# A change to a kernel

A Trainium2 kernel in raw Bass. Each change is traced through the code before it is run; then its result is given, and at the end why.

## The inputs

From the reference program:

~~~python
D_MODEL = 1024
BATCH = 1
SEQ = 256
DEPTH = 1
PLE_DIM = 256
GMLP_WIDTH = 1024
GMLP_GROUPS = 8
GMLP_CHUNK = 128
MOBA_HEADS = 8
MOBA_HEAD_DIM = 128
MOBA_WIDTH = MOBA_HEADS * MOBA_HEAD_DIM
MOBA_BLOCK = 256
MOBA_TOPK = 3
MOBA_QCHUNK = 32
REL_BUCKETS = 32
REL_MAX_DISTANCE = 1024
PEER_HEADS = 8
PEER_N_KEYS = 128
PEER_N_EXPERTS = PEER_N_KEYS * PEER_N_KEYS
PEER_TOPK = 16
PEER_KEY_DIM = 256
PEER_KEY_HALF = PEER_KEY_DIM // 2
PEER_TOK_CHUNK = 128
IN_WIDTHS = (GMLP_WIDTH, GMLP_WIDTH, MOBA_WIDTH, MOBA_WIDTH, MOBA_WIDTH, D_MODEL, D_MODEL)
IN_TOTAL = sum(IN_WIDTHS)
LN_EPS = 1e-5
NEG_INF = -1e30
_first_inputs = first_inputs
_narrow_inputs = first_inputs
DEPTH_2 = 2
N_MIXERS = 3
HEAD_DIM = 64
N_HEADS = D_MODEL // HEAD_DIM
D_FF = 4 * D_MODEL
ROPE_THETA = 10000.0
NORM_EPS = 1e-6
NEG_INF_2 = -1e30
NSA_KV_GROUPS = 4
NSA_CMP_LEN = 32
NSA_CMP_STRIDE = 16
NSA_CMP_HIDDEN = 4 * HEAD_DIM
NSA_SEL_LEN = 64
NSA_TOP_N = 16
NSA_WINDOW = 512
NSA_SEL_QBLOCK = 32
def setup_inputs(seed=0):
    out = dict(first_inputs(seed))
    for name, value in second_inputs(seed + 1).items():
        if name != "x":
            out[name + "_2"] = value
    for name, value in third_inputs(seed + 2).items():
        if name != "x":
            out[name + "_3"] = value
    return out
def setup_inputs(seed=0):
    import zlib
    import numpy as np
    out = dict(_drawn_inputs(seed))
    spreads = {}
    factors = {'norm_g_2': 8.0,
     'nsa_cmp_pos_2': 6.475,
     'fox_b_f_2': 3.433,
     'c_3': 3.462,
     'ada_w_3': 3.309,
     'ada_b_3': 8.0,
     'norm1_w_3': 8.0,
     'norm2_w_3': 8.0,
     'final_norm_w_3': 7.536,
     'm_w_in_3': 7.485,
     'm_i_bias_3': 24.396,
     'm_f_bias_3': 8.0,
     'm_conv_w_3': 8.0,
     'm_conv_b_3': 64.0,
     'm_norm_w_3': 8.0,
     'm_w_out_3': 7.55,
     'h_w_in_3': 6.355,
     'h_norm_w_3': 64.0,
     'h_w_out_3': 6.298,
     'ffn_w_gate_3': 6.019,
     'ffn_w_up_3': 5.619,
     'ffn_w_down_3': 5.657,
     'moe_router_3': 8.0,
     'moe_w_gate_3': 8.0,
     'moe_w_up_3': 7.524,
     'moe_w_down_3': 7.494}
    for name, (base, spread) in spreads.items():
        noise = np.random.default_rng([zlib.crc32(name.encode()), seed]).standard_normal(out[name].shape)
        drawn = base * np.exp(spread * noise) if base else spread * noise
        out[name] = jnp.asarray(drawn.astype(out[name].dtype))
    for name, factor in factors.items():
        out[name] = (out[name] * factor).astype(out[name].dtype)
    return out
~~~

## The kernel

This version passes the check below. Parts that the changes do not touch are left out, as marked.

~~~python
import math
from contextlib import ExitStack, contextmanager
import concourse.bass as bass
import numpy as np
from concourse import mybir
F32 = mybir.dt.float32
F32R = mybir.dt.float32r
BF16 = mybir.dt.bfloat16
U32 = mybir.dt.uint32
ALU = mybir.AluOpType
ACT = mybir.ActivationFunctionType
AX = mybir.AxisListType
P = 128
TOKENS = 256
TT = TOKENS // P
# ... lines 16 to 25 left out
HEADS_A, HEADS_B, HEADS_C = 8, 16, 8
# ... lines 27 to 31 left out
SLOTS = EXPERTS + EXTRA
# ... lines 33 to 35 left out
KEPT = 16
SPAN = 16
GROUP = 8
# ... lines 39 to 46 left out
ROWS_ON_PE = (SEARCH_CHUNKS + SPREAD_CHUNKS).count("a")
LATE_ROWS = [n for n, kind in enumerate(FORWARD_CHUNKS) if kind == "a"]
ROW_TILES = 6
BAND = 32
# ... lines 51 to 191 left out
def spread(ap, axis, n):
    shape = list(ap.shape)
    return ap.unsqueeze(axis).broadcast_to(shape[:axis] + [n] + shape[axis:])
# ... lines 195 to 201 left out
class Stream:
# ... lines 203 to 213 left out
    def slot(self, c):
        return self.ring[:, c % RING, :]
    def feed_quarters(self, sp, early):
        self.early = early + [self.loaded[0]]
        for q, landed in enumerate(self.early):
            o = slice(q * D, q * D + D)
            sp.dma_start(self.slot(0)[:, o], self.dram[0, :, o]).then_inc(landed, 16)
# ... lines 221 to 223 left out
    def feed(self, sp, n):
        end = min(self.taken + n + RING - 1, len(self.widths))
        while self.asked < end:
# ... lines 227 to 232 left out
            if c >= RING and turns >= 2 and not any(c - RING <= r < c + turns * RING for r in self.rows):
                with sp.Fori(0, turns) as i:
                    for s in range(RING):
                        sp.wait_ge(self.used, i * RING + (self.freed_before(c + s - RING) + 1))
                        src = self.dram[bass.ds(i * RING + (c + s), 1), :, 0:w].rearrange("a p n -> (a p) n")
                        sp.dma_start(self.slot(c + s)[:, 0:w], src).then_inc(self.loaded[(c + s) % RING], 16)
                self.asked += turns * RING
            else:
# ... lines 241 to 244 left out
                sp.dma_start(self.slot(c)[:, 0:w], self.dram[c, :, 0:w]).then_inc(self.loaded[c % RING], 16)
# ... lines 246 to 254 left out
class Parts:
    SLOTS = 4
    def __init__(self, stream, kinds, hi, lo, high_ready, split, block_used):
        self.stream, self.hi, self.lo = stream, hi, lo
        self.high_ready, self.split, self.block_used = high_ready, split, block_used
# ... lines 260 to 267 left out
    def place(self, buf, b):
        return buf[:, b % self.SLOTS, :].rearrange("p (k n) -> p k n", k=DK if self.blocks[b][1] == "t" else 2)
    def high(self, act, end):
        for b in range(self.n_high, min(end, len(self.blocks))):
# ... lines 272 to 277 left out
            act.activation(self.place(self.hi, b), self.raw(b), ACT.Copy).then_inc(self.high_ready, 1)
            self.n_high = b + 1
    def low(self, dve, end):
        for b in range(self.n_low, min(end, len(self.blocks))):
            dve.wait_ge(self.high_ready, b + 1)
            dve.tensor_tensor(self.place(self.lo, b), self.raw(b), self.place(self.hi, b), ALU.subtract).then_inc(self.split, 1)
            self.n_low = b + 1
    def take(self, pe):
# ... lines 286 to 291 left out
        pe.wait_ge(self.split, b + 1)
# ... lines 293 to 302 left out
def build(nc, d, widths, offsets):
    ctx = ExitStack()
    with ctx:
# ... lines 306 to 309 left out
        def sbuf(name, shape, dt=F32, mem=ctx):
            return mem.enter_context(buffer(name, shape, dt))
# ... lines 312 to 334 left out
        ps = ctx.enter_context(nc.psum_tensor("ps", [P, 8, WIDE], F32))
# ... lines 336 to 350 left out
        def product_t(pe, rhs, blocks, at, ready, freed, banks=4):
# ... lines 352 to 365 left out
        def product_n(pe, lhsT, at, ready, freed, tiles=TT, k_tiles=DK):
# ... lines 367 to 391 left out
        def parts_t(pe, weights, x_parts, at, ready, freed, x_ready=None):
# ... lines 393 to 409 left out
        def parts_n(pe, weights, x_parts, at, ready, freed, x_ready=None, halfway=None):
# ... lines 411 to 431 left out
        def bank_n(at, n=WIDE):
            return ps[:, 4 + 2 * (at % 2):6 + 2 * (at % 2), 0:n]
        ALL_T = [(n * P, P) for n in range(4)]
        def keep_warm(pe, n, bank):
            columns = ones[:].bitcast(BF16)
            for _ in range(n):
                pe.matmul(ps[:, bank, :], columns[:, 0:P], columns, start=True, stop=True, skip_group_check=True)
# ... lines 439 to 509 left out
        class PreNorm:
            SIGNALS = ("x_inverted", "x_scaled", "x_turned", "x_turned_read", "x_act_hi", "x_part_hi", "x_part_ready")
            def __init__(self, gain, x_parts, sems, mem, bias=None, xhat=None, whole=True):
                self.gain, self.parts, self.whole = gain, x_parts, whole
                self.bias = (lambda b: 0.0) if bias is None else bias
                self.inverted, self.scaled, self.turned, self.turned_read, self.act_hi, self.part_hi, self.ready = sems
# ... lines 516 to 518 left out
            def scale(self, dve):
                dve.reciprocal(rstd[:], x_root[:]).then_inc(self.inverted, 1)
                dve.wait_ge(self.inverted, 1)
                for t in range(TT):
                    dve.tensor_scalar(self.xhat[:, t, :], x[:, t, :], rstd[:, t:t + 1], None, ALU.mult).then_inc(self.scaled, 1)
            def turn(self, pe):
                keep_warm(pe, 7, 0)
                for t in range(TT):
                    pe.wait_ge(self.scaled, t + 1)
# ... lines 528 to 540 left out
            def split(self, dve):
                for b in range(DK):
                    if not self.whole:
                        dve.wait_ge(self.act_hi, b + 1)
                        dve.scalar_tensor_tensor(self.parts[1][:, b, :], self.turned_block(b), self.gain(b), self.parts[0][:, b, :],
                                                 ALU.mult, ALU.subtract).then_inc(self.ready, 1)
                        continue
                    dve.wait_ge(self.turned_read, b + 1)
                    if b % 2:
                        split_block(dve, hT, self.parts, b, self.part_hi, self.ready, b // 2)
                    else:
                        dve.wait_ge(self.act_hi, b // 2 + 1)
                        dve.tensor_tensor(self.parts[1][:, b, :], hT[:, b, :], self.parts[0][:, b, :],
                                          ALU.subtract).then_inc(self.ready, 1)
        with signals("x_loaded", "pool_step") as (x_loaded, pool_step), nc.Block() as block:
# ... lines 556 to 563 left out
            def _(pool):
# ... lines 565 to 574 left out
                for g in range(P // BAND):
                    pool.affine_select(out=band_row[:], in_=band_row[:], compare_op=ALU.not_equal, fill=1.0, base=-g * BAND,
                                       pattern=[[-1, BAND]], channel_multiplier=1).then_inc(pool_step, 1)
# ... lines 578 to 583 left out
        def mixers(mem):
            x_parts = token_parts(mem)
            uT, qT, kT = (sbuf(n, [P, DK, TOKENS], mem=mem) for n in ("uT", "qT", "kT"))
# ... lines 587 to 656 left out
            with signals("rel_loaded", "mixed", "mixed_read", "gated") as (rel_loaded, mixed, mixed_read, gated), \
# ... lines 658 to 673 left out
                def _(dve):
                    for g in range(8):
# ... lines 676 to 678 left out
                        dve.tensor_tensor(gate[:, g % 2, :].rearrange("p (t n) -> p t n", t=TT),
                                          ps[:, g % 4, 0:TOKENS].rearrange("p (t n) -> p t n", t=TT),
                                          spread(b_s[:, g, :], 1, TT), ALU.add).then_inc(mixed_read, 1)
# ... lines 682 to 833 left out
        class Attention:
# ... lines 835 to 846 left out
            def products(self, pe, fill=lambda pe, place: None):
                n, prob, prob_t = self.n, self.prob, self.prob_t
                for i in range(-1, n + 2):
                    if i + 1 < n:
                        if i >= 0:
                            pe.wait_ge(self.scores_read, i + 1)
                        self.scores(pe, i + 1).then_inc(self.scored, 1)
# ... lines 854 to 873 left out
            def softmax(self, dve):
                n, prob, top, total, part = self.n, self.prob, self.top, self.total, self.part
                step = Chain(dve, self.dve_step)
                for i in range(n + 1):
                    if i < n:
                        dve.wait_ge(self.scored, i + 1)
# ... lines 880 to 953 left out
        def feed_forward(kind, tiles, act_func, x_parts, gates=1, starts=True, stops=True, scale_by=None, work=None,
# ... lines 955 to 966 left out
            with signals("up_ready", "acted", "scaled_ready", "full_ready", "high_ready", "hidden_ready", "down_done",
# ... lines 968 to 1015 left out
                def _(pe):
                    def up(j, i=None):
# ... lines 1018 to 1021 left out
                        for g in range(gates):
                            out = ps[:, up_bank(j, g), :]
                            for k in range(DK):
# ... lines 1025 to 1031 left out
                                last = pe.matmul(out[:, 0:TOKENS], lo[:, o:o + P], x_hi[:, k, :], start=False, stop=(k == DK - 1),
                                                 skip_group_check=True)
                        last.then_inc(up_ready, 1)
                    def down(j, i=None):
# ... lines 1036 to 1038 left out
                        for t in range(TT):
                            tokens = slice(t * P, t * P + P)
                            for c in range(2):
# ... lines 1042 to 1047 left out
                                pe.matmul(out, hidden_hi[:, j % 2, tokens], lo[:, o:o + WIDE], start=False, stop=False,
                                          skip_group_check=True)
# ... lines 1050 to 1054 left out
                    def sum_rows(which):
                        pe.wait_ge(stream.row_used, which[-1] + 1)
                        for r in which:
                            band, n = r % 4 * BAND, ROWS_ON_PE + r
# ... lines 1059 to 1110 left out
                def _(dve):
# ... lines 1112 to 1118 left out
                    def step(j, i=None):
# ... lines 1120 to 1128 left out
                        elif kind == "peer":
                            group = (j + EARLY) // GROUP
                            slot = group % (KEPT // GROUP)
                            if j % GROUP == 0:
                                dve.wait_ge(gates_loaded[slot], 16 * (group // (KEPT // GROUP)))
# ... lines 1134 to 1176 left out
        def peer(mem):
# ... lines 1178 to 1184 left out
            def ada_row(pe, w, n):
                for k in [k for half in range(2) for k in range(half, DK, 2)]:
                    band = slice(k // 2 * BAND, k // 2 * BAND + BAND)
# ... lines 1188 to 1215 left out
            with ExitStack() as route:
                buf, p = params("peer", route)
                qT = sbuf("qT", [P, groups, TOKENS], mem=route)
                pT = p["pT"].rearrange("p (k n) -> p k n", k=2)
                high_parts = sbuf("weight_hi", [P, Parts.SLOTS, D], F32R, mem=route)
                with signals("params_loaded", "n_ready", "n_read", "t_ready", "t_read", "gate_biased", "gate_ready", "dve_step",
# ... lines 1222 to 1254 left out
                    def _(act):
# ... lines 1256 to 1258 left out
                        for b in range(groups):
                            weights.high(act, 8 + b + 4)
                            act.wait_ge(t_ready, b + 1)
                            act.activation(qT[:, b, :], ps[:, b % 4, 0:TOKENS], ACT.Copy).then_inc(t_read, 1)
# ... lines 1263 to 1311 left out
                with signals("scored", "score_read", "dve_step", "top_ready", "exped", "found_ready", "turned", "zeroed", "cond_ready",
# ... lines 1313 to 1320 left out
                    def _(pool):
                        pool.memset(cond_at[:], 0.0).then_inc(zeroed, 1)
# ... lines 1323 to 1343 left out
                    def _(dve):
# ... lines 1345 to 1363 left out
                        for t in range(TT):
# ... lines 1365 to 1407 left out
                            dve.tensor_tensor(g, g, spread(gate_sum[:], 2, TOPK), ALU.mult).then_inc(found_ready, 1)
                    @block.scalar
                    def _(act):
                        def keep_score(n):
                            act.wait_ge(scored, n + 1)
# ... lines 1413 to 1423 left out
                        for n in range(evictions):
                            keep_score(n)
                            if n == evictions // 2:
                                act.wait_ge(zeroed, 1)
# ... lines 1428 to 1444 left out
                    def _(pe):
                        for n in range(evictions):
# ... lines 1447 to 1452 left out
                            last.then_inc(scored, 1)
# ... lines 1454 to 1517 left out
        def load_gates(act, gates, slot, group):
            src = kept_gates.rearrange("b p (g n) -> b p g n", n=GROUP * SPAN)
            src = src[:, :, group, :] if type(group) is int else src[:, :, bass.ds(group, 1), :].rearrange("b p a n -> b p (a n)")
            act.dma_start(gates[:, slot].rearrange("p b j m -> p b (j m)"),
                          src.rearrange("b p n -> p b n")).then_inc(gates_loaded[slot], 16)
        def spread_gates(expert, key_no, gates, away, acted_of, ada_row, early_up):
            few = 4
            batch = 8
            near = 2
# ... lines 1527 to 1534 left out
            with signals("dve_step", "parts_ready", "columns_ready", "weighed", "placed", "placed_read", "early_ready", "early_read",
# ... lines 1536 to 1547 left out
                def _(dve):
# ... lines 1549 to 1563 left out
                    for n in range(batches):
                        b = n % 2
                        if n >= 2:
                            dve.wait_ge(placed, 2 * (n - 1))
# ... lines 1568 to 1574 left out
                def _(act):
# ... lines 1576 to 1581 left out
                    for s in range(steps):
                        n, at = s // per_block, s % per_block * few
                        got = ps[:, s % 4, :].rearrange("p (m j) -> p j m", m=few)
                        act.wait_ge(placed, s + 1)
# ... lines 1586 to 1589 left out
                        act.activation(away[n % 2][:, :, at:at + few], got[:, KEPT:KEYS, :], ACT.Copy).then_inc(placed_read, 1)
# ... lines 1591 to 1599 left out
                def _(pe):
# ... lines 1601 to 1607 left out
                    for s in range(steps):
# ... lines 1609 to 1618 left out
                        last.then_inc(placed, 1)
# ... lines 1620 to 1640 left out
        def early_down(acted_of, gates, work):
            full = work[:, 1]
            first = stream.taken
            with signals("full_ready", "high_ready", "hidden_ready", "down_done", "down_hi_ready", "down_split") as (
# ... lines 1645 to 1676 left out
                def _(dve):
                    def scale(j):
                        tokens = lambda ap: ap.rearrange("p (b m) -> p b m", m=SPAN)
                        group = j // GROUP
                        slot = group % (KEPT // GROUP)
                        if j % GROUP == 0 and j >= KEPT:
                            dve.wait_ge(gates_loaded[slot], 16 * (group // (KEPT // GROUP)))
# ... lines 1684 to 1695 left out
                def _(pe):
                    keep_warm(pe, 7, 0)
                    for j in range(EARLY):
# ... lines 1699 to 1701 left out
                        for t in range(TT):
                            tokens = slice(t * P, t * P + P)
                            for c in range(2):
                                o = c * WIDE
                                out = ps[:, 4 + 2 * t + c, :]
                                last = pe.matmul(out, hidden_hi[:, j % 2, tokens], hi[:, o:o + WIDE], start=(j == 0), stop=False,
                                                 skip_group_check=True)
# ... lines 1709 to 1712 left out
                                pe.matmul(out, hidden_hi[:, j % 2, tokens], lo[:, o:o + WIDE], start=False, stop=False,
                                          skip_group_check=True)
# ... lines 1715 to 1721 left out
        def post_norm(g, mixer=None, beside=None, attend=None, scratch=None):
            with signals("n_ready", "n_read", "squared", "rooted", "inverted", "y_weighed", "x_ready", "x_squared", *PARTS,
# ... lines 1724 to 1788 left out
                def _(dve):
                    if mixer is not None:
# ... lines 1791 to 1799 left out
                        dve.tensor_tensor(weighed_y[:, :, 0:WIDE], bank_n(0), spread(g[:, 0:WIDE], 1, TT), ALU.mult).then_inc(y_weighed, 1)
# ... lines 1801 to 1818 left out
        def nsa(mem):
            buf, p = params("nsa", mem)
            x_parts = token_parts(mem)
            with ExitStack() as mix:
# ... lines 1823 to 1835 left out
                with signals("params_loaded", "t_ready", "t_read", "n_ready", "n_read", "pool_step", "rot_made", "rotated", "with_sin",
# ... lines 1837 to 1903 left out
                    def _(dve):
# ... lines 1905 to 1907 left out
                        def sin(n):
# ... lines 1909 to 1911 left out
                            dve.tensor_tensor(part_sin[:, n % 2], ps[:, 6 + n % 2, :].rearrange("p (b n) -> p b n", b=2),
                                              spread(p["sin"], 1, 2), ALU.mult).then_inc(with_sin, 1)
# ... lines 1914 to 1933 left out
                    def _(pool):
# ... lines 1935 to 1955 left out
                        for n in range(pairs):
                            o = qk[:, 2 * n:2 * n + 2, :]
                            pool.wait_ge(with_sin, n + 1)
                            pool.tensor_tensor(o, o, spread(p["cos"], 1, 2), ALU.mult).then_inc(with_cos, 1)
# ... lines 1960 to 1977 left out
                with signals("hid_ready", "hid_done", "hid_turned", "hid_copied", "hid_spread", "k_ready", "k_kept", "v_ready", "v_kept",
# ... lines 1979 to 1985 left out
                    def _(pe):
# ... lines 1987 to 1998 left out
                        def scores():
                            pe.wait_ge(k_kept, 1)
                            for t in range(TT):
# ... lines 2002 to 2008 left out
                                last.then_inc(scored, 1)
# ... lines 2010 to 2065 left out
                    def _(dve):
                        step = Chain(dve, dve_step)
                        for t in range(TT):
                            o = prob[:, t]
                            dve.wait_ge(scored, t + 1)
# ... lines 2071 to 2078 left out
                            dve.tensor_tensor(o, o, spread(cmp_top[:, t, :], 2, N_CMP), ALU.subtract).then_inc(biased, 1)
                        for t in range(TT):
# ... lines 2081 to 2086 left out
                            dve.tensor_tensor(o, o, spread(cmp_top[:, t, :], 2, N_CMP), ALU.mult).then_inc(probs_ready, 1)
# ... lines 2088 to 2129 left out
        def fox(mem, buf_end):
            buf, p = params("fox", mem)
            x_parts = token_parts(mem)
            with ExitStack() as mix:
                qT = sbuf("qT", [P, DK, TOKENS], mem=mix)
                kT = sbuf("kT", [P, DK, TOKENS], mem=mix)
# ... lines 2136 to 2142 left out
                with signals("params_loaded", "t_ready", "t_read", "n_ready", "n_read", "act_step", "dve_step", "summed",
# ... lines 2144 to 2218 left out
                    def _(dve):
# ... lines 2220 to 2234 left out
                        for n in range(pairs):
                            dve.wait_ge(repeated, n + 1)
                            got = ps[:, n % 4, :].rearrange("p (b n) -> p b n", b=2)
# ... lines 2238 to 2273 left out
        def add_gated(gate, mixer=None, beside=None, ahead=None):
            with signals("n_ready", "n_read", "y_gated", "x_ready", "x_squared", "ahead_loaded", *PARTS, *(mixer.SIGNALS if mixer else ()),
# ... lines 2276 to 2326 left out
                def _(dve):
                    if mixer is not None:
# ... lines 2329 to 2331 left out
                        dve.tensor_tensor(gated_y[:, :, o], bank_n(0), spread(gate[:, o], 1, TT), ALU.mult).then_inc(y_gated, 1)
# ... lines 2333 to 2453 left out
        def mlstm(mem, x_parts, normalise):
# ... lines 2455 to 2464 left out
            with ExitStack() as conv, signals(
# ... lines 2466 to 2494 left out
                def _(pe):
# ... lines 2496 to 2518 left out
                    def scores(p):
                        for h in (2 * p, 2 * p + 1):
# ... lines 2521 to 2523 left out
                            pe.matmul(ps[:, h % 2, P:TRI], q[:, P:TOKENS], k, start=True, stop=True).then_inc(scored, 1)
                    def values(p):
                        for h in (2 * p, 2 * p + 1):
# ... lines 2527 to 2530 left out
                            pe.matmul(out[0], t[:, 0:P], val[0], start=True, stop=True, skip_group_check=True)
                            pe.matmul(out[1], t[:, P:2 * P], val[0], start=True, stop=False, skip_group_check=True)
                            last = pe.matmul(out[1], t[:, 2 * P:TRI], val[1], start=False, stop=True, skip_group_check=True)
# ... lines 2534 to 2552 left out
                def _(act):
# ... lines 2554 to 2583 left out
                    for g, heads in enumerate(halves):
# ... lines 2585 to 2611 left out
                def _(dve):
# ... lines 2613 to 2615 left out
                    norm.split(dve)
# ... lines 2617 to 2662 left out
                    for p in range(n_pairs):
                        dve.wait_ge(exped, p + 1)
                        s = total[:, 2 * p:2 * p + 2, :]
                        for h in (2 * p, 2 * p + 1):
                            dve.wait_ge(scored, h + 1)
# ... lines 2668 to 2680 left out
                @block.gpsimd
                def _(pool):
                    step = Chain(pool, pool_step)
                    step(pool.memset(pick[:].bitcast(F32), 0.0))
                    pool.affine_select(out=pick[:], in_=pick[:].bitcast(F32), compare_op=ALU.not_equal, fill=1.0, base=0,
# ... lines 2686 to 2702 stand in the diff
                half = levels[n]
                c = split(cum[:], half)
                ref = c[:, :, 0, half - 1:half].broadcast_to([P, HEADS_C * P // half, half])
                diff = diff_of(n)
                last = dve.tensor_tensor(diff[:, 0, :].rearrange("p (g w) -> p g w", w=half), c[:, :, 1, :], ref, ALU.subtract)
                if half == 2:
                    last = dve.tensor_tensor(diff[:, 1, 0:HEADS_C * P // 2].unsqueeze(2), ref[:, :, 0:1], c[:, :, 0, 0:1], ALU.subtract)
                elif half > 2:
                    last = dve.tensor_tensor(diff[:, 1, :].rearrange("p (g w) -> p g w", w=half), ref, c[:, :, 0, :], ALU.subtract)
                return last
# ... lines 2713 to 2726 stand in the diff
                              "scaled", "scored", "kept", "placed", "pool_step", "zeroed", "masks_ready", "blocked", "own_keys", "woven", *PARTS, *PreNorm.SIGNALS) as (
                    t_ready, t_read, n_ready, n_read, g_copied, act_step, dve_step, diff_ready, exped,
                    scaled, scored, kept, placed, pool_step, zeroed, masks_ready, blocked, own_keys, woven, *sems):
                weights = weight_parts("ttttnnnn", sems[:len(PARTS)], own)
                norm = normalise(x_parts, sems[len(PARTS):], own, out_gate)
# ... lines 2732 to 2746 left out
                def _(act):
# ... lines 2748 to 2750 left out
                    for at in range(16):
                        out, func = (qT, ACT.Silu) if at < 8 else (log_f, ACT.Copy)
# ... lines 2753 to 2757 left out
                    act.activation(kT[:], log_f[:], ACT.Sigmoid, scale=-1.0)
# ... lines 2759 to 2778 left out
                def _(dve):
# ... lines 2780 to 2782 left out
                    norm.split(dve)
# ... lines 2784 to 2804 left out
                    scale_k(dve, 0).then_inc(scaled, 1)
                    weights.low(dve, 32)
                    dve.wait_ge(scaled, 1)
# ... lines 2808 to 2811 left out
                def _(pool):
                    pool.memset(k_dec[0][:, :, P:TOKENS], 0.0)
                    pool.memset(q_dec[0][:, :, 0:P], 0.0)
            with ExitStack() as att:
                weight = sbuf("weight", [P, TT, HEADS_C, P], mem=att)
                weight_far = sbuf("weight_far", [P, HEADS_C, P], mem=att)
# ... lines 2818 to 2838 stand in the diff
                            half = levels[n]
                            segs = P // (2 * half)
                            got = pairs_of[:, m, :].rearrange("p (g a w) -> p g a w", a=2, w=half)[:, :, 1, :]
                            step(pool.memset(got, 1.0))
                            step(pool.affine_select(out=got, in_=got, compare_op=ALU.is_ge, fill=0.0, base=0,
                                                    pattern=[[-2 * half, segs], [0, half]], channel_multiplier=1))
                            step(pool.affine_select(out=got, in_=got, compare_op=ALU.is_ge, fill=0.0, base=half - 1,
                                                    pattern=[[2 * half, segs], [0, half]], channel_multiplier=-1))
                        for band in bands:
                            pool.tensor_copy(pair_bits[band], pairs_of[band, :, band]).then_inc(masks_ready, 1)
                    @block.vector
                    def _(dve):
                        def place(m):
                            if m == 0:
                                dve.wait_ge(masks_ready, len(bands))
                                dve.wait_ge(zeroed, 3)
# ... lines 2855 to 2862 stand in the diff
                            if 2 <= n < PLAIN + 2:
# ... lines 2864 to 2870 stand in the diff
                                last = scale_k(dve, n)
                            last.then_inc(scaled, 1)
# ... lines 2873 to 2883 stand in the diff
                    @block.scalar
                    def _(act):
                        def keep(n):
                            half = levels[n]
                            for t in range(TT if n else 1):
                                act.wait_ge(scored, 2 * n + t + 1)
                                for b in range(2):
                                    got = ps[:, 4 * (n % 2) + 2 * t + b, :].rearrange("p (h n) -> p h n", h=4)
                                    if n == 0:
                                        last = act.activation(weight_far[:, 4 * b:4 * b + 4, :], got, ACT.Copy)
                                        continue
                                    for o in range(0, P, 2 * half):
                                        last = act.activation(weight[o:o + half, t, 4 * b:4 * b + 4, o + half:o + 2 * half],
                                                              got[o:o + half, :, o + half:o + 2 * half], ACT.Copy)
                                if n:
                                    last.then_inc(kept, 1)
                            if n == 0:
                                last.then_inc(kept, 2)
                        for n in range(2, 8):
                            act.wait_ge(diff_ready, n + 1)
                            o = diff_of(n).rearrange("p a n -> p (a n)")[:, 0:HEADS_C * P * min(levels[n] + 1, 4) // 2]
# ... lines 2905 to 2911 stand in the diff
                            if n - 2 < PLAIN:
# ... lines 2913 to 2927 stand in the diff
                                for h in range(HEADS_C):
                                    s, u = (0, 1) if n == 0 else (t, t)
                                    if n == 0 and t == 1:
                                        break
                                    out = ps[:, 4 * (n % 2) + 2 * t + h // 4, h % 4 * P:h % 4 * P + P]
                                    q_t = q[:, h, u * P:u * P + P]
                                    if n > 0:
                                        out, q_t = (a.rearrange("p (g a w) -> p g a w", a=2, w=levels[n])[:, :, 1, :] for a in (out, q_t))
                                    m = levels[1] if n == 1 else P
                                    last = pe.matmul(out[0:m], k[:, h, s * P:s * P + m], q_t, start=True, stop=True)
                                if n == 0 and t == 1:
                                    continue
# ... lines 2940 to 2960 stand in the diff
                        pe.wait_ge(placed, 4)
                        for h in range(HEADS_C):
                            pe.matmul(out(1, h), weight_far[:, h, :], v[:, 0, h * P:h * P + P], start=(h % 4 == 0), stop=False,
                                      skip_group_check=True)
                        pe.wait_ge(woven, len(bands))
                        for h in range(HEADS_C):
                            val = [v[:, s, h * P:h * P + P] for s in range(TT)]
                            pe.matmul(out(1, h), weight[:, 1, h, :], val[1], start=False, stop=True, skip_group_check=True)
                            pe.matmul(out(0, h), weight[:, 0, h, :], val[0], start=True, stop=True, skip_group_check=True)
            decayed.close()
            return HeadNorm(v, out_gate, DK, token_parts(mem))
        def mixture(normalise, scratch):
            with signals("logits_ready", "nat_ready", "nat_high", "nat_split", "shares_ready", "exped", "assigned_ready", "ranked",
# ... lines 2974 to 2987 left out
                best_no = sbuf("best_no", [P, TT, EXPERTS], U32, mem=own)
# ... lines 2989 to 2994 left out
                place = sbuf("place", [P, TT, SLOTS], mem=own)
# ... lines 2996 to 3001 left out
                picked_no = sbuf("picked_no", [P, EXTRA], U32, mem=own)
# ... lines 3003 to 3071 left out
                def _(pe):
# ... lines 3073 to 3085 left out
                    keep_warm(pe, 4, 7)
                    pe.wait_ge(assigned_ready, 1)
                    pe.wait_ge(tables_ready, 1)
                    pe.matmul(ps[:, 6, 0:EXPERTS], sooner, assigned[:, 0, :], start=True, stop=True, skip_group_check=True)
                    for n, lhsT in ((1, sooner), (2, ones[:, 0:P])):
                        to = ps[:, 6, n * EXPERTS:n * EXPERTS + EXPERTS]
                        pe.matmul(to, lhsT, assigned[:, 1, :], start=True, stop=False, skip_group_check=True)
                        last = pe.matmul(to, ones[:, 0:P], assigned[:, 0, :], start=False, stop=True, skip_group_check=True)
                    last.then_inc(ranked, 1)
                    def gather(pair, k):
                        slots = pair_slots(pair)
                        for a, nat in enumerate((nat_hi, nat_lo)):
                            for t in range(TT):
                                last = pe.matmul(gather_bank(pair, k)[:, a, :], nat[:, t, k * P:k * P + P],
                                                 seat[:, t, slots[0]:slots[-1] + 1, :].rearrange("p s n -> p (s n)"),
                                                 start=(t == 0), stop=(t == 1), skip_group_check=True)
                        last.then_inc(gathered, 1)
                    def turn_seat(s):
                        for t in range(TT):
                            pe.matmul(seat_bank[:, t * P:t * P + P], seat[:, t, s, :], unit[:], start=True, stop=True, skip_group_check=True)
                        for t in range(TT):
                            last = pe.matmul(share_bank, seat[:, t, s, :], share_parts[:, t, s, :],
                                             start=(t == 0), stop=(t == 1), skip_group_check=True)
                        last.then_inc(sel_made, 1)
                    def up(g, half):
# ... lines 3111 to 3114 left out
                        for k in range(4 * half, 4 * half + 4):
# ... lines 3116 to 3119 left out
                            pe.matmul(to, taken_hi[:, s % 3, k, :], hi, start=(k == 0), stop=False, skip_group_check=True)
                            pe.matmul(to, taken_hi[:, s % 3, k, :], lo, start=False, stop=False, skip_group_check=True)
                            last = pe.matmul(to, taken_lo[:, s % 3, k, :], hi, start=False, stop=(k == DK - 1), skip_group_check=True)
# ... lines 3123 to 3126 left out
                    def down(g):
                        pe.wait_ge(down_split, g + 1)
                        first, end = g % EXPERT_TILES == 0, g % EXPERT_TILES == EXPERT_TILES - 1
                        for c in range(2):
                            o = slice(c * WIDE, c * WIDE + WIDE)
                            pe.matmul(ps[:, 2 + c, :], hidden_hi[:, g % 2, :], down_hi[:, g % 2, o], start=first, stop=False,
                                      skip_group_check=True)
                            pe.matmul(ps[:, 2 + c, :], hidden_hi[:, g % 2, :], down_lo[:, g % 2, o], start=False, stop=False,
                                      skip_group_check=True)
                        for c in range(2):
                            o = slice(c * WIDE, c * WIDE + WIDE)
                            last = pe.matmul(ps[:, 2 + c, :], hidden_lo[:, g % 2, :], down_hi[:, g % 2, o], start=False, stop=end,
                                             skip_group_check=True)
                        last.then_inc(down_done, 1)
                    def scatter(s):
                        pe.wait_ge(sel_kept, s + 1)
                        pe.wait_ge(y_split, s + 1)
                        for t in range(TT):
                            for c in range(2):
                                o = slice(c * WIDE, c * WIDE + WIDE)
                                pe.matmul(ps[:, 4 + 2 * t + c, :], seat_t[:, s % 2, t * P:t * P + P], slot_y_hi[:, o],
                                          start=(s == 0), stop=False, skip_group_check=True)
# ... lines 3149 to 3291 left out
                def _(act):
# ... lines 3293 to 3298 left out
                    def keep_gathered(pair, k):
# ... lines 3300 to 3302 left out
                        for a, to in enumerate((taken_hi, taken_lo)):
                            got = gather_bank(pair, k)[:, a, :].rearrange("p (s n) -> p s n", n=P)
# ... lines 3305 to 3424 left out
        at, offsets[section] = 0, {}
# ... lines 3426 to 3443 left out
~~~

## The check

Each version is built for the chip and then run in the instruction-level simulator with its race detector on. The run must end, and the outputs must be finite and agree with the reference within bounds. A version can fail by a data race, a semaphore race, a deadlock, NaN or inf, wrong values, a read of memory that it has not written, or a refusal by the build. The simulator fills memory that was never written with NaN and refuses most reads of bytes that still belong to an earlier tile. The race detector takes semaphore waits and drains, with what follows from them, as order. Queue order serves between TensorE's matmuls and transposes, except in the row-tile case below; on another engine it does not order a compute instruction's write after an earlier compute instruction's read, whatever the distance. It also counts as data races, when nothing orders them, two engines on one PSUM bank and 32-partition quadrant, reads included; two matmuls from different row tiles of one tiling mode into one bank and quadrant; and two Pool instructions in which different Q7 cores both read or both write the same 16 partitions, the cores being counted from each operand's start partition. A wait on an engine's compute instruction covers its earlier compute instructions. Most reads of SBUF or PSUM bytes last written under another tensor's name are refused, padding included.

## Change 1, to the kernel above

~~~diff
--- before.py
+++ after.py
@@ -2686,17 +2686,20 @@
                                        pattern=[[-1, HEADS_C], [0, P]], channel_multiplier=1).then_inc(pick_ready, 1)
             return HeadNorm(v, out_gate, 0, x_parts)
         def hgrn2(mem, normalise):
-            qT = sbuf("qT", [P, HEADS_C, TOKENS], mem=mem)
             kT = sbuf("kT", [P, HEADS_C, TOKENS], mem=mem)
             cum = sbuf("cum", [P, HEADS_C, TOKENS], mem=mem)
             v = sbuf("v", [P, TT, D], mem=mem)
             out_gate = sbuf("out_gate", [P, TT, D], mem=mem)
             decayed = mem.enter_context(ExitStack())
-            q_dec = [sbuf("q_dec", [P, HEADS_C, TOKENS], mem=decayed)]
+            q_both = sbuf("q_both", [P, 2, HEADS_C, TOKENS], mem=decayed)
+            qT = q_both[:, 0]
+            q_dec = [q_both[:, 1]]
             k_dec = [sbuf("k_dec", [P, HEADS_C, TOKENS], mem=decayed)]
             diffs = [hT[:].rearrange("p k n -> p (k n)").rearrange("p (a n) -> p a n", a=2)]
             diff_of = lambda n: diffs[n >= 2 and n % 2 == 0]
             levels = [P >> n for n in range(8)]
+            def slot(n):
+                return (n - 1) % 2 if n else 0
             def split(a, half):
                 return a.rearrange("p h (g a w) -> p (h g) a w", a=2, w=half)
             def decays(dve, n):
@@ -2713,14 +2716,14 @@
             def scale_q(dve, n):
                 half = levels[n]
                 e = diff_of(n).rearrange("p a (g w) -> p a g w", w=half)
-                return dve.tensor_tensor(split(q_dec[n % 2][:], half)[:, :, 1, :], split(qT[:], half)[:, :, 1, :], e[:, 0], ALU.mult)
+                return dve.tensor_tensor(split(q_dec[slot(n)][:], half)[:, :, 1, :], split(qT[:], half)[:, :, 1, :], e[:, 0], ALU.mult)
             def scale_k(dve, n):
                 half = levels[n]
                 if half == 2:
-                    return dve.tensor_tensor(split(k_dec[n % 2][:], half)[:, :, 0, 0:1], split(kT[:], half)[:, :, 0, 0:1],
+                    return dve.tensor_tensor(split(k_dec[slot(n)][:], half)[:, :, 0, 0:1], split(kT[:], half)[:, :, 0, 0:1],
                                              diff_of(n)[:, 1, 0:HEADS_C * P // 2].unsqueeze(2), ALU.mult)
                 e = diff_of(n).rearrange("p a (g w) -> p a g w", w=half)
-                return dve.tensor_tensor(split(k_dec[n % 2][:], half)[:, :, 0, :], split(kT[:], half)[:, :, 0, :], e[:, 1], ALU.mult)
+                return dve.tensor_tensor(split(k_dec[slot(n)][:], half)[:, :, 0, :], split(kT[:], half)[:, :, 0, :], e[:, 1], ALU.mult)
             own = ExitStack()
             x_parts = token_parts(own)
             with own, signals("t_ready", "t_read", "n_ready", "n_read", "g_copied", "act_step", "dve_step", "diff_ready", "exped",
@@ -2818,21 +2821,22 @@
                 q_dec.append(sbuf("q_dec", [P, HEADS_C, TOKENS], mem=att))
                 k_dec.append(sbuf("k_dec", [P, HEADS_C, TOKENS], mem=att))
                 diffs.append(sbuf("diff", [P, 2, HEADS_C * P], mem=att)[:])
-                fine = (3, 8, 4, 5, 6, 7)
+                fine = (3, 4, 5, 6, 7)
+                masks = (*fine, 8)
                 near = sbuf("near_weight", [P, TT * HEADS_C, BAND], mem=att)
-                pairs_of = sbuf("pairs_of", [P, len(fine), P], mem=att)
-                pair_bits = sbuf("pair_bits", [P, len(fine), BAND], U32, mem=att)
+                pairs_of = sbuf("pairs_of", [P, len(masks), P], mem=att)
+                pair_bits = sbuf("pair_bits", [P, len(masks), BAND], U32, mem=att)
                 bands = [slice(o, o + BAND) for o in range(0, P, BAND)]
                 with nc.Block() as block:
                     @block.gpsimd
                     def _(pool):
                         step = Chain(pool, pool_step)
                         pool.memset(weight[:], 0.0).then_inc(zeroed, 1)
-                        pool.memset(split(q_dec[1][:], P // 2)[:, :, 0, :], 0.0)
-                        pool.memset(split(k_dec[1][:], P // 2)[:, :, 1, :], 0.0).then_inc(zeroed, 1)
+                        pool.memset(split(q_dec[1][:], P // 4)[:, :, 0, :], 0.0)
+                        pool.memset(split(k_dec[1][:], P // 4)[:, :, 1, :], 0.0).then_inc(zeroed, 1)
                         pool.memset(near[:], 0.0).then_inc(zeroed, 1)
                         step(pool.memset(pairs_of[:], 0.0))
-                        for m, n in enumerate(fine):
+                        for m, n in enumerate(masks):
                             if n == 8:
                                 step(pool.tensor_copy(pairs_of[:, m, :], ident[:]))
                                 continue
@@ -2855,8 +2859,15 @@
                             else:
                                 dve.wait_ge(placed, m)
                             dve.wait_ge(blocked, m + 1)
-                            got = ps[:, 4 + m % 4, :].rearrange("p (h n) -> p h n", n=BAND)
-                            dve.copy_predicated(near[:], spread(pair_bits[:, m, :], 1, TT * HEADS_C), got).then_inc(placed, 1)
+                            if fine[m] < 7:
+                                got = ps[:, 4 + m, :].rearrange("p (h n) -> p h n", n=BAND)
+                                dve.copy_predicated(near[:], spread(pair_bits[:, m, :], 1, TT * HEADS_C), got).then_inc(placed, 1)
+                                return
+                            got = ps[:, 0:2, :].rearrange("p t (h a n) -> p (t h) a n", a=2, n=BAND)
+                            dve.copy_predicated(near[:], spread(pair_bits[:, m + 1, :], 1, TT * HEADS_C), got[:, :, 0, :]).then_inc(placed, 1)
+                            dve.wait_ge(placed, m + 1)
+                            dve.copy_predicated(near[:, :, 1::2], spread(pair_bits[:, m, 1::2], 1, TT * HEADS_C),
+                                                got[:, :, 1, 1::2]).then_inc(placed, 1)
                         decays(dve, 2).then_inc(diff_ready, 1)
                         for n in range(1, 8):
                             dve.wait_ge(exped, n + 1)
@@ -2864,7 +2875,9 @@
                                 dve.wait_ge(scored, 2 * (n - 2) + 2)
                             elif n >= PLAIN + 2:
                                 dve.wait_ge(blocked, fine.index(n - 2) + 1)
-                            if n == 3:
+                            if n == 1:
+                                dve.wait_ge(scored, 2)
+                            if n == 2:
                                 dve.wait_ge(zeroed, 2)
                             last = scale_q(dve, n)
                             if levels[n] > 1:
@@ -2873,11 +2886,11 @@
                             if n + 2 < 8:
                                 dve.wait_ge(scaled, n + 1)
                                 decays(dve, n + 2).then_inc(diff_ready, 1)
-                            if n >= 4:
+                            if 4 <= n < 6:
                                 place(n - 4)
-                        place(4)
-                        place(5)
-                        dve.wait_ge(placed, len(fine))
+                        for m in range(2, len(fine)):
+                            place(m)
+                        dve.wait_ge(placed, len(masks))
                         for band in bands[0:2]:
                             dve.tensor_copy(weight[band, :, :, band],
                                             near[band].rearrange("p (t h) n -> p t h n", t=TT)).then_inc(woven, 1)
@@ -2905,7 +2918,7 @@
                             act.activation(o, o, ACT.Exp).then_inc(exped, 1)
                             if levels[n] == 2:
                                 act.wait_ge(blocked, fine.index(n - 2) + 1)
-                                act.activation(split(k_dec[n % 2][:], 2)[:, :, 0, 1:2], split(kT[:], 2)[:, :, 0, 1:2],
+                                act.activation(split(k_dec[slot(n)][:], 2)[:, :, 0, 1:2], split(kT[:], 2)[:, :, 0, 1:2],
                                                ACT.Copy).then_inc(own_keys, 1)
                             if n == 3:
                                 act.wait_ge(zeroed, 1)
@@ -2913,15 +2926,17 @@
                                 keep(n - 2)
                         act.activation(out_gate[:], out_gate[:], ACT.Silu)
                         act.activation(root_of_one[:], ones[:, 0:1], ACT.Sqrt)
-                        act.wait_ge(placed, len(fine))
+                        act.wait_ge(placed, len(masks))
                         for band in bands[2:]:
                             act.activation(weight[band, :, :, band], near[band].rearrange("p (t h) n -> p t h n", t=TT),
                                            ACT.Copy).then_inc(woven, 1)
                     @block.tensor
                     def _(pe):
                         for n in range(PLAIN):
+                            if n:
+                                keep_warm(pe, 11 - 2 * n, 2)
                             pe.wait_ge(scaled, n + 1)
-                            q, k = q_dec[n % 2], k_dec[n % 2]
+                            q, k = q_dec[slot(n)], k_dec[slot(n)]
                             for t in range(TT):
                                 if n == 2:
                                     pe.wait_ge(kept, t + 1)
@@ -2940,21 +2955,21 @@
                                 last.then_inc(scored, 1 if n else 2)
                         pe.wait_ge(kept, 4)
                         for m, n in enumerate(fine):
-                            if n < 8:
-                                pe.wait_ge(scaled, n + 1)
+                            pe.wait_ge(scaled, n + 1)
                             if n == 6:
                                 pe.wait_ge(own_keys, 1)
-                            q = q_dec[n % 2] if n < 8 else qT
-                            k = k_dec[n % 2] if n < 7 else kT
-                            if m >= 4:
-                                pe.wait_ge(placed, m - 3)
+                            k = k_dec[slot(n)] if n < 7 else kT
                             for t in range(TT):
                                 for h in range(HEADS_C):
-                                    at = (t * HEADS_C + h) * BAND
                                     for band in bands:
                                         own_tokens = slice(t * P + band.start, t * P + band.stop)
-                                        last = pe.matmul(ps[band, 4 + m % 4, at:at + BAND], k[:, h, own_tokens], q[:, h, own_tokens],
-                                                         start=True, stop=True, skip_group_check=True)
+                                        if n < 7:
+                                            at = (t * HEADS_C + h) * BAND
+                                            got, moving = ps[band, 4 + m, at:at + BAND], q_dec[slot(n)][:, h, own_tokens]
+                                        else:
+                                            got = ps[band, t, 2 * h * BAND:2 * (h + 1) * BAND].rearrange("p (a n) -> p a n", a=2)
+                                            moving = q_both[:, :, h, own_tokens]
+                                        last = pe.matmul(got, k[:, h, own_tokens], moving, start=True, stop=True, skip_group_check=True)
                             last.then_inc(blocked, 1)
                         def out(t, h):
                             return ps[:, 4 + 2 * t + h // 4, h % 4 * P:h % 4 * P + P]
~~~

### Trace

1. Inventory, in diff order.
- Allocation: `qT` leaves `mem`. `q_both` [P, 2, HEADS_C, TOKENS] in `decayed` now holds `qT` (plane 0) and `q_dec[0]` (plane 1). `slot(n)` is new.
- `scale_q`, `scale_k`: the index becomes `slot(n)`.
- Masks: `fine` is (3,4,5,6,7), `masks` adds 8 at the end, and `pairs_of` and `pair_bits` keep six planes. The Pool memsets of slot 1 use blocks of P//4.
- `place`: m<4 reads bank 4+m. m=4 reads banks 0 and 1 with two predicated copies.
- DVE loop: `scored` 2 is awaited at n=1 and `zeroed` 2 at n=2; `place` runs in the loop only for n=4 and 5.
- ACT: `own_keys` goes to `slot(n)`, and the `placed` wait uses `len(masks)`.
- PE: `keep_warm` into bank 2, operands by `slot`, n=7 into banks 0 and 1 with a two-plane moving operand, and `placed` waits removed.

2. Storage. The old `qT` and `q_dec` were 8 KiB each per partition; `q_both` is 16 KiB. The peak inside `att` is therefore unchanged. `qT` now dies at `decayed.close()`. Its last printed reader is the n=7 matmul, inside the `att` block, and `token_parts(mem)` comes after the close. Integer indexing that yields an AP already occurs as `gates[:, slot]`. In `split`, h steps 256 and TOKENS is 256, so `(h g)` still merges.

3. Slots. For n=0..7, `slot` gives 0,0,1,0,1,0,1,0. Is each overwrite held until the last reader finishes?
- n=1 overwrites n=0. PE's n=0 increments `scored` by 2, and `dve.wait_ge(scored, 2)` holds it. PE's n=0 needs only `scaled` 1, raised in the block before, so no cycle forms.
- n=2 is the first use of slot 1, behind `zeroed` 2.
- n=3 over n=1 waits `scored` 2*(1)+2=4. n=4 over n=2 waits 6. This takes PLAIN as 3, whose definition is left out but which fits `fine` starting at 3.
- n=5 over n=3 waits `blocked` 1; n=6 over n=4 waits 2; n=7 over n=5 waits `fine.index(5)+1` = 3.
Each count names exactly the previous user of that slot.

4. Is every byte written before PE reads it? In slot 0, Pool zeroes q tokens 0:128 and k tokens 128:256 in the earlier block, and n=0 writes the other halves. At n=1 PE reads only odd 64-blocks of q and `k[..., s*P:s*P+64]`, the even blocks, all fresh. In slot 1, n=2 writes odd 32-blocks of q and even 32-blocks of k. PE reads all 128 k tokens (`m = P`), and the odd ones are the Pool zeros of `split(k_dec[1][:], P // 4)[:, :, 1, :]`. From n=3 on, the other half-blocks hold finite older values, which the masks drop.

5. `own_keys` at n=6 writes `k_dec[1]`, last read by PE at n=4. `fine.index(4)+1` = 2 is awaited. DVE's n=6 `scale_k` writes element 0:1 and ACT writes 1:2, so the bytes are disjoint. PE waits `own_keys` before n=6.

6. Warm-up. n=1 issues 9 matmuls and n=2 issues 7, all into bank 2. Scores at n=0 use banks 0 and 1, at n=1 banks 4 to 7, at n=2 banks 0 to 3. ACT's `keep(0)` reads banks 0 and 1, and `keep(1)` reads 4 to 7. Nobody reads bank 2 until `keep(2)`, which waits `scored` 5 and 6, after PE's later start=True writes. TensorE writes land in issue order, as the Trainium skill's "PSUM — Partial Sum Buffer" states, so the scores win.

7. Fine products. n=3..6 go to banks 4,5,6,7 once each, behind `kept` 4: `keep(0)` gives 2 and `keep(1)` gives 2, so banks 4 to 7 have been read. No bank repeats, so the removed `placed` waits had only the reuse for m>=4 to guard.

8. n=7 writes banks 0 and 1, which `keep(2)` reads at t=0, while PE has explicitly waited only for `kept` 4, not 6. Is that a bank race? ACT runs `keep(2)` in its n=4 trip, before the exps of n=5, 6, 7. DVE's n=7 trip waits `exped` 8, an increment by an ACT instruction issued after `keep(2)`, and such a wait covers earlier ACT instructions. DVE then raises `scaled` to 8, and PE's `pe.wait_ge(scaled, n + 1)` asks for 8. The order is there by way of DVE.

9. Shapes at n=7. Moving `q_both[:, :, h, own_tokens]` is [128,2,32], and the output columns 64h to 64h+63 are viewed [32,2,32]; eight heads fill 512 columns, one bank per t. The plane step is 2048 elements, inside a 16-bit step. Stationary is `kT`, 32 columns, output start partition 0/32/64/96, with contraction over all 128 rows, so there is one row tile. Every product is start/stop alone, so cleared bits destroy no partial sum. Three-dimensional moving operands already occur at n=1.

10. `place(4)`. `ps[:, 0:2, :]` as `(t h) a n` merges: t step 512 = 8*64, giving [P,16,2,32]. Plane a=0 is qT·kT under `pair_bits[:, 5]`, the identity plane, since `masks[5]` is 8. Plane a=1 is decayed q·kT under `pair_bits[:, 4]`, level 7. Half is 1 there, so allowed q columns are odd only, and `1::2` on `near`, mask and source drops none; all three are [P,16,16]. No printed passing line uses a stepped slice, and the Trainium skill does not say how the builder parses one. Numerically the stride is plain, and fp32 reads keep element alignment.

11. Counting `placed`. m=0..3 raise it to 1..4. m=4 waits `placed` 4 and `blocked` 5, its first copy raises 5, `dve.wait_ge(placed, m + 1)` takes 5, and the second raises 6 = `len(masks)`. ACT and DVE both wait 6 before reading `near`. PE's `placed` 4 before `out(1, h)` into banks 6 and 7 means `place(3)` has read bank 7. `out(0, h)` into 4 and 5 follows `woven` 4. Meanwhile `place(4)` reads only banks 0 and 1.

12. Deadlock by hand. DVE n=4 `place(0)` needs `blocked` 1 (PE n=3, `scaled` 4). n=5 raises `scaled` 6 before `place(1)`, which needs `blocked` 2 (`scaled` 5). ACT n=6 needs `blocked` 2. DVE n=7 needs `blocked` 3, which needs `scaled` 6, and `exped` 8, whose diff came at n=5. `place(2)` and `place(3)` need `blocked` 3 and 4; `blocked` 4 needs `scaled` 7 and `own_keys`. `place(4)` needs `scaled` 8. No cycle.

13. Pool. The identity copy is now the last mask step. Its argument is built before `step` sees it, so `Chain` can only wait afterwards; the body is left out. The band copies, whose Q7 cores differ from the full-height copy's in all bands but the first, then follow that wait as they followed the last `affine_select`.

14. Weighing. No fault is found. The riskiest new access is n=7 into banks 0 and 1 against `keep(2)`, closed by `dve.wait_ge(exped, n + 1)` feeding `scaled` 8. Left over are the stepped slices and the shifted addresses of `v` and `out_gate`, whose unseen users cannot be judged. The forecast is a pass.

Verdict before the run: it passes the check (chance of passing: 86 in 100).

### Result

The version passed the check. It also gave the right result on a Trainium2 chip.

## Why change 1 passed

A near version read memory that it had not written, or went out of bounds:

~~~text
RuntimeError: Attempt to read data for sbuf tensor k_dec_2 (id: 215) accessed memory that's potentially conflicting with
  - weight_hi_11 (line 311, 
~~~

From that version to this one:

~~~diff
--- before.py
+++ after.py
@@ -2833,6 +2833,6 @@
                         step = Chain(pool, pool_step)
                         pool.memset(weight[:], 0.0).then_inc(zeroed, 1)
-                        pool.memset(split(q_dec[1][:], P // 2)[:, :, 0, :], 0.0)
-                        pool.memset(split(k_dec[1][:], P // 2)[:, :, 1, :], 0.0).then_inc(zeroed, 1)
+                        pool.memset(split(q_dec[1][:], P // 4)[:, :, 0, :], 0.0)
+                        pool.memset(split(k_dec[1][:], P // 4)[:, :, 1, :], 0.0).then_inc(zeroed, 1)
                         pool.memset(near[:], 0.0).then_inc(zeroed, 1)
                         step(pool.memset(pairs_of[:], 0.0))
~~~

The easiest place to break is slot 1. `slot(2)` is 1, so level 2 (half 32) is the first user of `q_dec[1]` and `k_dec[1]`; in the kernel before, it was level 1 (half 64).

`scale_k` writes only even 32-blocks of k: 0–31 and 64–95 in each 128 tokens. At n=2 PE takes `m = P`, so it reads all 128. The odd blocks come only from `pool.memset(split(k_dec[1][:], P // 4)[:, :, 1, :], 0.0)`, and DVE's `dve.wait_ge(zeroed, 2)` at n=2 orders that before `scaled` 3, for which PE waits.

The near version kept `P // 2`. Its memset covers 64–127, so 32–63 of each half stays unwritten under the name `k_dec_2`. The message names a read of `k_dec_2` conflicting with `weight_hi_11`, the earlier owner. The reader is likely the n=2 score matmul, though the printed message does not name it. The rule is the check's: most reads of bytes last written under another tensor's name are refused.

Before this change `P // 2` was right, because level 1 wrote even 64-blocks and the memset the odd ones. The q memset needs `P // 4` too: with `P // 2`, tokens 64–71 and 80–87 of each 128 would still be unwritten when the n=4 products read all of q. That fault was not run on its own.

The trace in hindsight. The forecast was right. Step 4 decided it: it found that PE reads all 128 k tokens at n=2 and named the `P // 4` memset as the source of the odd 32-blocks. Step 3 placed the `zeroed` 2 wait at the first use of slot 1.

Step 14 ranked the bank 0 and 1 reuse as riskiest, while the near run failed at the bytes of step 4. The pass settles the stepped slices of step 10 and, for this run, the shifted allocations. Step 3 took PLAIN as 3 from a left-out line, and step 13 rested on the unseen body of `Chain`.

To carry over. When a change of slot mapping gives a buffer a different first user, recompute the one-time zero fill against the blocks that user writes and the full range the matmul reads, and see that the wait on the fill comes before the first read or overwrite of the filled bytes.
